# Post-norm gain moved into the output-projection evacuation for every layer, with paired residual updates on the Vector engine

A Trainium2 kernel in raw Bass, reviewed for correctness before it was run.

## The reference

~~~python
import jax, jax.numpy as jnp
from jax import lax
import numpy as np
D_MODEL = 1024
BATCH = 1
SEQ = 1024
DEPTH = 4
DEC_BATCH = 8
DEC_SEQ = 1
PAST_LEN = 1024
PAGE_SIZE = 128
N_MIXERS = 3
N_LAYERS_A = (DEPTH + 2) // 3
N_LAYERS_B = (DEPTH + 1) // 3
N_LAYERS_C = DEPTH // 3
NORM_EPS = 1e-6
LN_EPS = 1e-5
A_EXPAND = 2
D_A = A_EXPAND * D_MODEL
CHUNK = 128
A_GROUPS = 4
HEAD_DIM = 64
N_HEADS = D_MODEL // HEAD_DIM
N_KV_HEADS = N_HEADS // 8
Q_PER_KV = N_HEADS // N_KV_HEADS
WINDOW = 128
ROPE_THETA = 10000.0
D_RNN = D_MODEL
C_BLOCKS = 4
C_BLOCK_W = D_RNN // C_BLOCKS
CONV_W = 4
LRU_C = 8.0
kernel_name = 'hybrid_gmlp_swa_rglru_decode_step'
def rms_norm(x, g):
    xf = x.astype(jnp.float32)
    y = xf * lax.rsqrt(jnp.mean(xf * xf, axis=-1, keepdims=True) + NORM_EPS)
    return (y * g.astype(jnp.float32)).astype(x.dtype)
def layer_norm(x, g, b):
    xf = x.astype(jnp.float32)
    mu = jnp.mean(xf, axis=-1, keepdims=True)
    var = jnp.mean(jnp.square(xf - mu), axis=-1, keepdims=True)
    y = (xf - mu) * lax.rsqrt(var + LN_EPS)
    return (y * g.astype(jnp.float32) + b.astype(jnp.float32)).astype(x.dtype)
def rope(x, pos):
    half = HEAD_DIM // 2
    inv_freq = ROPE_THETA ** (-jnp.arange(half, dtype=jnp.float32) / half)
    ang = pos.astype(jnp.float32)[:, None] * inv_freq[None, :]
    cos = jnp.cos(ang)[:, None, :]
    sin = jnp.sin(ang)[:, None, :]
    xf = x.astype(jnp.float32)
    x1, x2 = xf[..., :half], xf[..., half:]
    return jnp.concatenate([x1 * cos - x2 * sin, x2 * cos + x1 * sin], axis=-1).astype(x.dtype)
def sink_softmax(scores, mask, sinks):
    s = jnp.where(mask, scores.astype(jnp.float32), -jnp.inf)
    sink = sinks.astype(jnp.float32)[..., None, None]
    m = jnp.maximum(jnp.max(s, axis=-1, keepdims=True), sink)
    e = jnp.exp(s - m)
    return e / (jnp.sum(e, axis=-1, keepdims=True) + jnp.exp(sink - m))
def mixer_a(h, w_in, ln_g, ln_b, w_s, b_s, w_out):
    bsz, t_len, _ = h.shape
    u, v, g = jnp.split(h @ w_in, 3, axis=-1)
    u = jax.nn.gelu(u)
    v = layer_norm(jax.nn.gelu(v), ln_g, ln_b)
    n_chunks = -(-t_len // CHUNK)
    pad = n_chunks * CHUNK - t_len
    vc = jnp.pad(v, ((0, 0), (0, pad), (0, 0))).reshape(bsz, n_chunks, CHUNK, A_GROUPS, D_A // A_GROUPS)
    causal = jnp.tril(jnp.ones((CHUNK, CHUNK), dtype=bool))
    ws = jnp.where(causal[None], w_s, 0.0)
    mixed = jnp.einsum('gts,bnsgc->bntgc', ws, vc) + b_s.T[None, None, :, :, None]
    mixed = mixed.reshape(bsz, n_chunks * CHUNK, D_A)[:, :t_len]
    out = (u * mixed * jax.nn.silu(g)) @ w_out
    return out, v
def project_b(h, w_in):
    bsz, t_len, _ = h.shape
    qd, kd = N_HEADS * HEAD_DIM, N_KV_HEADS * HEAD_DIM
    z = h @ w_in
    q = z[..., :qd].reshape(bsz, t_len, N_HEADS, HEAD_DIM)
    k = z[..., qd:qd + kd].reshape(bsz, t_len, N_KV_HEADS, HEAD_DIM)
    v = z[..., qd + kd:qd + 2 * kd].reshape(bsz, t_len, N_KV_HEADS, HEAD_DIM)
    g = z[..., qd + 2 * kd:]
    return q, k, v, g
def mixer_b_prompt(h, w_in, sinks, w_out):
    bsz, t_len, _ = h.shape
    q, k, v, g = project_b(h, w_in)
    pos = jnp.arange(t_len, dtype=jnp.int32)
    q, k = rope(q, pos), rope(k, pos)
    nb = t_len // WINDOW
    qb = q.reshape(bsz, nb, WINDOW, N_KV_HEADS, Q_PER_KV, HEAD_DIM)
    kb = k.reshape(bsz, nb, WINDOW, N_KV_HEADS, HEAD_DIM)
    vb = v.reshape(bsz, nb, WINDOW, N_KV_HEADS, HEAD_DIM)
    prev = lambda a: jnp.pad(a, ((0, 0), (1, 0), (0, 0), (0, 0), (0, 0)))[:, :-1]
    kk = jnp.concatenate([prev(kb), kb], axis=2)
    vv = jnp.concatenate([prev(vb), vb], axis=2)
    scores = jnp.einsum('bnqkgd,bnskd->bnkgqs', qb, kk) * (HEAD_DIM ** -0.5)
    blk = jnp.arange(nb)[:, None, None]
    qpos = blk * WINDOW + jnp.arange(WINDOW)[None, :, None]
    kpos = (blk - 1) * WINDOW + jnp.arange(2 * WINDOW)[None, None, :]
    mask = (kpos <= qpos) & (qpos - kpos <= WINDOW) & (kpos >= 0)
    p = sink_softmax(scores, mask[None, :, None, None], sinks.reshape(N_KV_HEADS, Q_PER_KV))
    o = jnp.einsum('bnkgqs,bnskd->bnqkgd', p.astype(vv.dtype), vv).reshape(bsz, t_len, N_HEADS * HEAD_DIM)
    out = (o * jax.nn.silu(g)) @ w_out
    keep = min(WINDOW, t_len)
    return out, k[:, t_len - keep:], v[:, t_len - keep:]
def mixer_b_sample(h, buf_k, buf_v, w_in, sinks, w_out):
    bsz, t_len, _ = h.shape
    wb = buf_k.shape[1]
    q, k, v, g = project_b(h, w_in)
    qpos = PAST_LEN + jnp.arange(t_len, dtype=jnp.int32)
    q, k = rope(q, qpos), rope(k, qpos)
    kk = jnp.concatenate([buf_k.astype(k.dtype), k], axis=1)
    vv = jnp.concatenate([buf_v.astype(v.dtype), v], axis=1)
    kpos = jnp.concatenate([PAST_LEN - wb + jnp.arange(wb, dtype=jnp.int32), qpos])
    qg = q.reshape(bsz, t_len, N_KV_HEADS, Q_PER_KV, HEAD_DIM)
    scores = jnp.einsum('btkgd,bskd->bkgts', qg, kk) * (HEAD_DIM ** -0.5)
    mask = (kpos[None, :] <= qpos[:, None]) & (qpos[:, None] - kpos[None, :] <= WINDOW)
    p = sink_softmax(scores, mask, sinks.reshape(N_KV_HEADS, Q_PER_KV))
    o = jnp.einsum('bkgts,bskd->btkgd', p.astype(vv.dtype), vv).reshape(bsz, t_len, N_HEADS * HEAD_DIM)
    out = (o * jax.nn.silu(g)) @ w_out
    keep = min(WINDOW, wb + t_len)
    return out, kk[:, wb + t_len - keep:], vv[:, wb + t_len - keep:]
def mixer_c(h, conv_buf, h0, pos, w_in, conv_w, conv_b, w_a, b_a, w_x, b_x, lam, w_out):
    bsz, t_len, _ = h.shape
    xr, g = jnp.split(h @ w_in, 2, axis=-1)
    xpad = jnp.concatenate([conv_buf.astype(xr.dtype), xr], axis=1)
    xc = conv_b + xpad[:, 0:t_len] * conv_w[0]
    for tap in range(1, CONV_W):
        xc = xc + xpad[:, tap:tap + t_len] * conv_w[tap]
    new_conv = xpad[:, t_len:]
    xblk = xc.reshape(bsz, t_len, C_BLOCKS, C_BLOCK_W)
    r = jax.nn.sigmoid(jnp.einsum('btnc,ncd->btnd', xblk, w_a).reshape(bsz, t_len, D_RNN) + b_a)
    i_gate = jax.nn.sigmoid(jnp.einsum('btnc,ncd->btnd', xblk, w_x).reshape(bsz, t_len, D_RNN) + b_x)
    log_a = -LRU_C * r.astype(jnp.float32) * jax.nn.softplus(-lam.astype(jnp.float32))
    a = jnp.exp(log_a)
    mult = jnp.sqrt(-jnp.expm1(2.0 * log_a))
    mult = jnp.where((pos == 0)[None, :, None], 1.0, mult)
    bterm = mult * (i_gate * xc).astype(jnp.float32)
    bterm = bterm.at[:, 0].add(a[:, 0] * h0.astype(jnp.float32))
    def combine(left, right):
        a1, b1 = left
        a2, b2 = right
        return a1 * a2, a2 * b1 + b2
    _, hs = lax.associative_scan(combine, (a, bterm), axis=1)
    out = (hs.astype(h.dtype) * jax.nn.silu(g)) @ w_out
    return out, new_conv, hs[:, -1]
def setup_inputs(seed: int = 0) -> dict:
    key = jax.random.key(seed)
    ks = jax.random.split(key, 32)
    f32 = jnp.float32
    def nrm(k, shape, scale):
        return jax.random.normal(k, shape, f32) * scale
    w_buf = min(WINDOW, PAST_LEN)
    qkvg = 2 * N_HEADS * HEAD_DIM + 2 * N_KV_HEADS * HEAD_DIM
    u = jax.random.uniform(ks[29], (N_LAYERS_C, D_RNN), f32, 0.9, 0.999)
    base = u ** (1.0 / LRU_C)
    c_lam = jnp.log(base) - jnp.log1p(-base)
    return {
        'x_prompt': nrm(ks[0], (BATCH, SEQ, D_MODEL), 1.0),
        'x_sample': nrm(ks[1], (DEC_BATCH, DEC_SEQ, D_MODEL), 1.0),
        'cache_b_k': nrm(ks[2], (N_LAYERS_B, DEC_BATCH, w_buf, N_KV_HEADS, HEAD_DIM), 1.0),
        'cache_b_v': nrm(ks[3], (N_LAYERS_B, DEC_BATCH, w_buf, N_KV_HEADS, HEAD_DIM), 1.0),
        'state_c_conv': nrm(ks[4], (N_LAYERS_C, DEC_BATCH, CONV_W - 1, D_RNN), 1.0),
        'state_c_h': nrm(ks[5], (N_LAYERS_C, DEC_BATCH, D_RNN), 0.5),
        'norm_pre': 1.0 + nrm(ks[6], (DEPTH, D_MODEL), 0.02),
        'norm_post': 1.0 + nrm(ks[7], (DEPTH, D_MODEL), 0.02),
        'a_w_in': nrm(ks[8], (N_LAYERS_A, D_MODEL, 3 * D_A), D_MODEL ** -0.5),
        'a_ln_g': 1.0 + nrm(ks[9], (N_LAYERS_A, D_A), 0.02),
        'a_ln_b': nrm(ks[10], (N_LAYERS_A, D_A), 0.02),
        'a_w_s': nrm(ks[11], (N_LAYERS_A, A_GROUPS, CHUNK, CHUNK), CHUNK ** -0.5),
        'a_b_s': 1.0 + nrm(ks[12], (N_LAYERS_A, A_GROUPS, CHUNK), 0.02),
        'a_w_out': nrm(ks[13], (N_LAYERS_A, D_A, D_MODEL), D_A ** -0.5),
        'b_w_in': nrm(ks[14], (N_LAYERS_B, D_MODEL, qkvg), D_MODEL ** -0.5),
        'b_sinks': nrm(ks[15], (N_LAYERS_B, N_HEADS), 1.0),
        'b_w_out': nrm(ks[16], (N_LAYERS_B, N_HEADS * HEAD_DIM, D_MODEL), (N_HEADS * HEAD_DIM) ** -0.5),
        'c_w_in': nrm(ks[17], (N_LAYERS_C, D_MODEL, 2 * D_RNN), D_MODEL ** -0.5),
        'c_conv_w': nrm(ks[18], (N_LAYERS_C, CONV_W, D_RNN), CONV_W ** -0.5),
        'c_conv_b': nrm(ks[19], (N_LAYERS_C, D_RNN), 0.02),
        'c_w_a': nrm(ks[20], (N_LAYERS_C, C_BLOCKS, C_BLOCK_W, C_BLOCK_W), C_BLOCK_W ** -0.5),
        'c_b_a': nrm(ks[21], (N_LAYERS_C, D_RNN), 0.02),
        'c_w_x': nrm(ks[22], (N_LAYERS_C, C_BLOCKS, C_BLOCK_W, C_BLOCK_W), C_BLOCK_W ** -0.5),
        'c_b_x': nrm(ks[23], (N_LAYERS_C, D_RNN), 0.02),
        'c_lam': c_lam,
        'c_w_out': nrm(ks[24], (N_LAYERS_C, D_RNN, D_MODEL), D_RNN ** -0.5),
    }
def reference(x_prompt, x_sample, cache_b_k, cache_b_v, state_c_conv, state_c_h,
              norm_pre, norm_post,
              a_w_in, a_ln_g, a_ln_b, a_w_s, a_b_s, a_w_out,
              b_w_in, b_sinks, b_w_out,
              c_w_in, c_conv_w, c_conv_b, c_w_a, c_b_a, c_w_x, c_b_x, c_lam, c_w_out):
    xp, xs = x_prompt, x_sample
    pos_p = jnp.arange(xp.shape[1], dtype=jnp.int32)
    pos_s = PAST_LEN + jnp.arange(xs.shape[1], dtype=jnp.int32)
    a_v_s = []
    b_kp, b_vp, b_ks, b_vs = [], [], [], []
    c_cp, c_hp, c_cs, c_hs = [], [], [], []
    for i in range(DEPTH):
        kind, j = i % N_MIXERS, i // N_MIXERS
        hp = rms_norm(xp, norm_pre[i])
        hs = rms_norm(xs, norm_pre[i])
        if kind == 0:
            yp, _ = mixer_a(hp, a_w_in[j], a_ln_g[j], a_ln_b[j], a_w_s[j], a_b_s[j], a_w_out[j])
            ys, vs = mixer_a(hs, a_w_in[j], a_ln_g[j], a_ln_b[j], a_w_s[j], a_b_s[j], a_w_out[j])
            a_v_s.append(vs)
        elif kind == 1:
            yp, kp, vp = mixer_b_prompt(hp, b_w_in[j], b_sinks[j], b_w_out[j])
            ys, ks_, vs_ = mixer_b_sample(hs, cache_b_k[j], cache_b_v[j], b_w_in[j], b_sinks[j], b_w_out[j])
            b_kp.append(kp); b_vp.append(vp); b_ks.append(ks_); b_vs.append(vs_)
        else:
            yp, cp, hlp = mixer_c(hp, jnp.zeros((hp.shape[0], CONV_W - 1, D_RNN), hp.dtype),
                                  jnp.zeros((hp.shape[0], D_RNN), jnp.float32), pos_p,
                                  c_w_in[j], c_conv_w[j], c_conv_b[j], c_w_a[j], c_b_a[j],
                                  c_w_x[j], c_b_x[j], c_lam[j], c_w_out[j])
            ys, cs, hls = mixer_c(hs, state_c_conv[j], state_c_h[j], pos_s,
                                  c_w_in[j], c_conv_w[j], c_conv_b[j], c_w_a[j], c_b_a[j],
                                  c_w_x[j], c_b_x[j], c_lam[j], c_w_out[j])
            c_cp.append(cp); c_hp.append(hlp); c_cs.append(cs); c_hs.append(hls)
        xp = xp + rms_norm(yp, norm_post[i])
        xs = xs + rms_norm(ys, norm_post[i])
    new_a_v_sample = jnp.stack(a_v_s)
    new_b_k_prompt = jnp.stack(b_kp)
    new_b_v_prompt = jnp.stack(b_vp)
    new_b_k_sample = jnp.stack(b_ks)
    new_b_v_sample = jnp.stack(b_vs)
    new_c_conv_prompt = jnp.stack(c_cp)
    new_c_h_prompt = jnp.stack(c_hp)
    new_c_conv_sample = jnp.stack(c_cs)
    new_c_h_sample = jnp.stack(c_hs)
    return (xp, xs, new_a_v_sample, new_b_k_prompt, new_b_v_prompt, new_b_k_sample, new_b_v_sample,
            new_c_conv_prompt, new_c_h_prompt, new_c_conv_sample, new_c_h_sample)
_drawn_inputs = setup_inputs
def setup_inputs(seed=0):
    import zlib
    import numpy as np
    out = dict(_drawn_inputs(seed))
    spreads = {}
    factors = {'a_ln_g': 2.811,
     'a_ln_b': 2.839,
     'a_b_s': 3.085,
     'b_sinks': 3.856,
     'c_b_a': 8.0,
     'c_b_x': 7.028}
    for name, (base, spread) in spreads.items():
        noise = np.random.default_rng([zlib.crc32(name.encode()), seed]).standard_normal(out[name].shape)
        drawn = base * np.exp(spread * noise) if base else spread * noise
        out[name] = __import__('jax').numpy.asarray(drawn.astype(out[name].dtype))
    for name, factor in factors.items():
        out[name] = (out[name] * factor).astype(out[name].dtype)
    return out
~~~

## The kernel before

This version passed the check below.

Parts that the change does not touch are left out, as marked.

~~~python
from contextlib import ExitStack
import numpy as np
import concourse.bass as bass
from concourse import mybir
F32 = mybir.dt.float32
F32R = mybir.dt.float32r
ALU = mybir.AluOpType
ACT = mybir.ActivationFunctionType
AX = mybir.AxisListType
P = 128
D = 1024
KT = D // P
T = 1024
NS = 8
NT = T + NS
CH = 3
CW = NT // CH
TILE = NT * 4
DA = 2048
MA = DA // P
NH, HD, NKV = 16, 64, 2
WIN = 128
NBLK = T // WIN
CONV = 4
NEG = -1e30
W_RING = 3
SCALE = HD ** -0.5
A_EARLY = 3
LAST = KT - 3
TRIPLE = ((0, 0), (1, 0), (2, 0), (0, 1), (0, 2), (1, 1), (2, 1), (1, 2), (2, 2))
SQ_RING = 15
X_PARTS = (4, 2, 2)
A_PLAIN = 6
A_PAIRS = (3 * MA - A_PLAIN) // 2
V_PAIRS = (MA - A_PLAIN) // 2
HT = KT // 2
HN = NT // 2
QW = HN // 2
N_OPS = 7
N_UNITS = (3 * MA + 2 * KT) * 2 + (2 * KT + 2 + KT) + (2 * KT + 4 + KT)
# ... lines 41 to 56 left out
PER_LAYER = {
# ... lines 58 to 75 left out
def build(nc, io):
    with ExitStack() as ctx:
        def sem(name):
            return ctx.enter_context(nc.semaphore(name))
        base = (nc.sbuf_base + 31) // 32 * 32
        W_AT = base
        X_AT = W_AT + 3 * 2 * 4096
        R_AT = [X_AT + KT * TILE, X_AT + KT * TILE + MA * TILE]
        S_AT = R_AT[1] + MA * TILE
        END = nc.sbuf_usable_end
# ... lines 86 to 123 left out
        ps = ctx.enter_context(nc.psum_tensor("ps", [P, 8, 512], F32))
# ... lines 125 to 141 left out
        for i, kind in enumerate("abca"):
            L = Layer()
            L.i, L.kind, L.j = i, kind, i // 3
            hreg = [0, 1, 0, 1][i]
            H_AT, O_AT = R_AT[hreg], R_AT[1 - hreg]
# ... lines 147 to 342 left out
        FIRST, SECOND = slice(0, HN), slice(HN, NT)
        PAIR_STARTS = (True, True, False, True, False, False, False)
        SUMS_AT = {"t1": (1, 2), "t3": (4, 6), "t2": (8, 10), "t4": (12, 14)}
        T_ORDER = (("t1", 0), ("t1", 1), ("t3", 0), ("t3", 1), ("t2", 0), ("t2", 1), ("t4", 0), ("t4", 1))
        T_PLACE = {"t1": (0, FIRST), "t3": (0, SECOND), "t2": (HT, SECOND), "t4": (HT, FIRST)}
# ... lines 348 to 378 left out
        V_ORDER = list(range(A_PLAIN)) + [m for p in range(V_PAIRS) for m in (A_PLAIN + 2 * p + 1, A_PLAIN + 2 * p)]
# ... lines 380 to 391 left out
        STEPS = 4 * NBLK
        LATE = 30
        HALF = KT // 2
        STEP_PIECES = {0: ((2, 0, KT),), 1: ((3, 0, HALF),), 2: ((3, HALF, KT), (4, 0, KT)),
# ... lines 396 to 416 left out
        def _(sp):
# ... lines 418 to 596 left out
            Y_GROUPS = ((0, 0, 4), (0, 4, 8), (1, 0, 4), (1, 4, 8), (2, 0, 4), (2, 4, 6), (2, 6, 8))
# ... lines 598 to 603 left out
        def _(pool):
# ... lines 605 to 618 left out
            LA, LB, LC, LZ = layers
            normals(LB)
        @block.tensor
        def _(pe):
            def product(slot, w, hi, lo, ready=None, free=None, between=None):
                for k in range(KT):
                    if ready is not None:
# ... lines 626 to 635 left out
                return mm
            def unit(w, slot, u, r, hi, lo, ready=None, free=None, between=None):
                pe.wait_ge(w_lo_done, weighed(u))
                if r >= 2:
                    pe.wait_ge(evac[slot], 3 * (r // 2))
                mm = product(slot, w, hi, lo, ready, free, between)
                if free is not None:
                    nc.tensor.drain().then_inc(result, 3)
                else:
                    mm.then_inc(result, 3)
            def piece_of(slot, u, ch, hi, lo, halfway=None):
                for k in range(KT):
                    if halfway is not None and k == KT // 2:
# ... lines 649 to 653 left out
            def unit_by_parts(u, r, hi, lo, spread=None):
                pe.wait_ge(w_lo_done, weighed(u))
                for ch in range(CH):
                    if spread is not None and ch == 1:
                        spread(2)
                    pe.wait_ge(evac[r % 2], 3 * (r // 2) - 2 + ch)
                    piece_of(r % 2, u, ch, hi, lo).then_inc(result, 1)
            def units(n, u, r, hi, lo, ready=None):
# ... lines 662 to 666 left out
            def post(L, c):
                if c:
                    pe.wait_ge(*L.yroot.at(c))
                pe.wait_ge(*summed(L, 1, c))
                pe.wait_ge(*squared(L, 2, c))
                nc.tensor.matmul(ps[:, 6, 0:CW], ones[:, :], ssq[:, part(c)], start=True, stop=False)
                nc.tensor.matmul(ps[:, 6, 0:CW], ones[:, :], rx[:, part(c)], start=False, stop=True).then_inc(L.yssq_mm.sem, 1)
            def last_triple(L, hi, lo):
                u, r = L.u1 - 3, L.r1 - 3
                def piece(j, c):
                    slot = triple_slot(j)
                    if c == 0:
                        pe.wait_ge(w_lo_done, weighed(u + j))
                    pe.wait_ge(evac[slot], 3 * (r // 2) + emptied(0, c) if j == 2 else 3 * ((r + j) // 2))
                    sum_inside = last and (j, c) == (1, 2)
                    piece_of(slot, u + j, c, hi, lo, (lambda: post(L, 1)) if sum_inside else None).then_inc(result, 1)
                last = L is layers[-1]
                for j, c in TRIPLE:
# ... lines 685 to 689 left out
            def first_pair(L, prev):
# ... lines 691 to 698 left out
                def square_sum(k, c):
# ... lines 700 to 702 left out
                    if k == 3:
                        if c == 1 and prev is not None:
                            pe.wait_ge(*prev.yroot.at(CH))
                        if c == 2:
                            pe.wait_ge(*L.root.at(1))
# ... lines 708 to 711 left out
                def spread_sum(c):
                    pe.wait_ge(*L.sq_copy.at(c + 1))
                    nc.tensor.matmul(ps[:, 7 - c % 2, 0:CW], ones[:, :], rx[:, part(c)], start=True, stop=True).then_inc(L.ssq_mm.sem, 1)
                if prev is None:
                    pe.wait_ge(w_first_low, 1)
                else:
                    pe.wait_ge(w_lo_done, weighed(u))
                for c in range(CH):
                    for j in range(2):
                        if r:
                            pe.wait_ge(evac[j], 3 * (r // 2) + (emptied(2, c) - 6 if j == triple_slot(2) else c - 2))
                    if c == 0:
                        for k in range(KT):
# ... lines 725 to 750 left out
            def layer_a(L):
# ... lines 752 to 756 left out
                def turn(m):
                    pe.wait_ge(*L.vst.at(m + 1))
                    pe.wait_ge(*L.mixed.at(m)) if not (m == 0) else pe.wait_ge(*L.stat.at(2 * CH))
                    for b in range(NBLK):
                        for half in range(2):
# ... lines 762 to 789 left out
                def bank_free(p, i):
                    turned = p == A_PAIRS - 1
                    if i == 0:
                        pe.wait_ge(*L.comb.at(4 * p - (1 if turned else 3))) if p else pe.wait_ge(evac[0], 3 * ((r + A_PLAIN) // 2))
                    elif i == 1:
                        pe.wait_ge(*L.comb.at(4 * p - (3 if turned else 1))) if p else pe.wait_ge(evac[1], 3 * ((r + A_PLAIN) // 2))
                    elif i == 2:
                        pe.wait_ge(*L.copied.at(3 * p + 1))
# ... lines 798 to 855 left out
            def layer_b(L):
# ... lines 857 to 867 left out
                def piece(p, first=0, end=KT):
# ... lines 869 to 871 left out
                    if first == 0:
                        if p >= 2:
                            pe.wait_ge(*L.piece_read.at(p - 1))
                        else:
                            pe.wait_ge(evac[0], 3 * ((r + 6) // 2))
                    for k in range(first, end):
                        for t, (wt, mv) in enumerate(((w_hi, L.h_hi), (w_hi, L.h_lo), (w_lo, L.h_hi))):
# ... lines 879 to 882 left out
                def scores(i):
# ... lines 884 to 886 left out
                    if i == 0:
                        pe.wait_ge(*L.kset.at(1))
                        pe.wait_ge(evac[0], 3 * ((r + 6) // 2))
                        pe.wait_ge(evac[1], 3 * ((r + 6) // 2))
                    else:
                        pe.wait_ge(*L.B.at(i))
# ... lines 893 to 911 left out
                def values(i):
# ... lines 913 to 925 left out
                    mm.then_inc(L.PV.sem, 1)
                def out_part(j, ch, ks):
                    w, slot = u + 18 + j, j % 2
                    for k in ks:
# ... lines 930 to 1005 left out
            def layer_c(L):
# ... lines 1007 to 1012 left out
                def gate_unit(n):
# ... lines 1014 to 1017 left out
                    for q in range(4):
                        slot = (first + q) % 2
                        pe.wait_ge(evac[slot], 3 * ((first + q) // 2))
                        for i in range(2):
                            for t, (wt, mv) in enumerate(((w_hi, L.xc_hi[:, i]), (w_hi, L.xc_lo[i]), (w_lo, L.xc_hi[:, i]))):
# ... lines 1023 to 1041 left out
                    layer_c(L)
            post(layers[-1], 2)
        @block.scalar
        def _(act):
            act.dma_start(g_pre[:], io["g_pre"]).then_inc(gains, 16)
            nc.scalar.preload_act_table_set("natural_log_exp_and_others")
            def w_high(u):
                if u < N_UNITS:
                    act.wait_ge(w_loaded[ring(u)], 16 * (ordinal[u] // W_RING + 1))
                    nc.scalar.activation(w_hi[:, ring(u)], w_raw[:, ring(u)], ACT.Copy).then_inc(w_hi_done, 1)
            def cross(prev, L):
                def out_squares(j, c):
                    slot = triple_slot(j)
                    if prev.kind == "a":
                        if j == 2:
                            act.wait_ge(result, triple_done(prev, j, c))
                            act.dma_start(x[:, 2:2 + A_EARLY, part(c)], prev.saved.rearrange("k p n -> p k n")[:, 2:2 + A_EARLY, part(c)]
                                          ).then_inc(x_own[c], 16)
                        act.wait_ge(*prev.acc_done.at(LAST + TRIPLE.index((j, c)) + 1))
                        src = prev.acc[:, LAST + j, part(c)]
                    else:
                        act.wait_ge(result, triple_done(prev, j, c))
                        src = ps[:, 3 * slot + c, 0:CW]
                    if j < 2 and (j, c) != (0, 0):
                        squares = [t for t in TRIPLE if t[0] < 2]
                        act.wait_ge(*summed(prev, *squares[squares.index((j, c)) - 1]))
                    nc.scalar.activation(rx[:, part(c)] if j == 2 else sq_own[:, :], src, ACT.Square).then_inc(prev.ysq_done.sem, 1)
                    if L is None:
                        nc.scalar.activation(src, src, ACT.Copy, scale=g_post[:, prev.i, LAST + j:LAST + j + 1])
                    if prev.kind != "a":
                        nc.scalar.activation(prev.acc[:, LAST + j, part(c)], src, ACT.Copy).then_inc(evac[slot], 1)
                def inverse_root(c, sums, signal, copies=1):
                    nc.scalar.activation(rx[:, part(c)], sums, ACT.Ln, scale=1.0 / (copies * D), bias=eps[:, 0:1])
                    nc.scalar.drain()
                    nc.scalar.activation(rx[:, part(c)], rx[:, part(c)], ACT.Exp, scale=-0.5).then_inc(signal.sem, 1)
                def root_post(c):
                    act.wait_ge(*prev.yssq_mm.at(c + 1))
                    inverse_root(c, ps[:, 6, 0:CW], prev.yroot)
                def copy_sums(c):
                    act.wait_ge(*L.sq_sum.at(c + 1))
                    nc.scalar.activation(rx[:, part(c)], ps[:, 7 - c % 2, 0:CW], ACT.Copy).then_inc(L.sq_copy.sem, 1)
                def root_pre(c):
                    act.wait_ge(*L.ssq_mm.at(c + 1))
                    inverse_root(c, ps[:, 7 - c % 2, 0:CW], L.root, 32)
                def tiles(c, ks):
                    for k in ks:
                        if prev is None:
                            act.wait_ge(x_in[c][k * X_PARTS[c] // KT], 16)
                        else:
                            act.wait_ge(*prev.x_new.at(KT * c + k + 1))
                        nc.scalar.activation(L.h_hi[:, k, part(c)], x[:, k, part(c)], ACT.Copy, scale=g_pre[:, L.i, k:k + 1]
                                             ).then_inc(L.hi_done.sem, 1)
                        n = KT * c + k - SQ_RING
                        if n >= 0:
                            act.wait_ge(*(L.sq_sum.at(n // KT + 1) if n % KT >= 4 else L.sq_used.at(n // KT + 1)))
                        nc.scalar.activation(square_place(L, c, k), x[:, k, part(c)], ACT.Square).then_inc(L.sq_done.sem, 1)
                if prev is not None:
                    nc.scalar.preload_act_table_set("natural_log_exp_and_others")
                if prev is None:
                    act.wait_ge(gains, 16)
                    act.wait_ge(setup, 1)
                    act.wait_ge(w_first, 16)
                    nc.scalar.activation(w_hi[:, 0, 0:4], w_raw[:, 0, 0:4], ACT.Copy).then_inc(w_first_high, 1)
                    tiles(0, range(0, 2))
                    act.wait_ge(w_loaded[0], 16)
                    nc.scalar.activation(w_hi[:, 0, 4:8], w_raw[:, 0, 4:8], ACT.Copy).then_inc(w_hi_done, 1)
                    tiles(0, range(2, 4))
                    w_high(1)
                    tiles(0, range(4, KT))
                else:
                    def h_tiles(c, ks):
                        if L is not None:
                            tiles(c, ks)
# ... lines 1115 to 1142 left out
                if L is not None:
                    if prev is None:
                        tiles(1, range(0, 6))
                        copy_sums(0)
                        tiles(1, range(6, 7))
                    w_high(L.u0 + 2)
                    tiles(1, range(7, KT))
                    root_pre(0)
                    tiles(2, range(0, 2))
                    copy_sums(1)
                    tiles(2, range(2, KT))
                    root_pre(1)
                    copy_sums(2)
                    if L.kind == "a":
                        act.wait_ge(*L.h_done.at(CH * KT))
                        if L.i:
                            act.wait_ge(*L.x_saved.at(16 * CH))
                        for k in range(HT):
                            nc.scalar.activation(x[:, k, :], x[:, k, :], ACT.Copy, scale=g_pre[:, L.i, k:k + 1]).then_inc(L.t_scaled.sem, 1)
                    root_pre(2)
                    w_high(L.u0 + 3)
            def x_back(L, tiles=range(KT)):
                for k in tiles:
                    act.dma_start(x[:, k, :], L.saved[k]).then_inc(L.x_back.sem, 16)
            def out_single(L, r):
                for m in range(LAST):
                    w_high(L.u1 - KT + m + 2)
                    act.wait_ge(result, 3 * (r + m + 1))
                    nc.scalar.activation(chunks(L.acc[:, m, :]), psum_result((r + m) % 2), ACT.Copy)
                    nc.scalar.drain().then_inc(evac[(r + m) % 2], 3)
                    act.wait_ge(*L.yssq_done.at(m)) if m else None
                    nc.scalar.activation(sqt[:], L.acc[:, m, :], ACT.Square).then_inc(L.ysq_done.sem, 1)
            def layer_a(L):
                def t_high(n):
                    name, j = T_ORDER[n]
                    act.wait_ge(*L.t_sum.at(SUMS_AT[name][j]))
                    if n == 6:
                        act.wait_ge(result, 3 * (L.r0 + A_PLAIN))
                    nc.scalar.activation(t_part(L, False, name, j), t_raw(name, j), ACT.Copy).then_inc(L.t_high.sem, 1)
                def gelu(n):
                    m = V_ORDER[n]
                    nc.scalar.activation(v_tile(L, m), v_tile(L, m), ACT.Gelu_apprx_tanh)
                    nc.scalar.drain().then_inc(L.act_done.sem, 1)
                def square(n):
                    if n:
                        act.wait_ge(*L.vsum_done.at(2 * n))
                    nc.scalar.activation(sqt[:], v_tile(L, V_ORDER[n]), ACT.Square).then_inc(L.vsq.sem, 1)
                def operand_high(s_):
                    p, i = divmod(s_, N_OPS)
                    if i in (0, 3, 5):
                        q = 2 * (p % 2) + (i == 5)
                        act.wait_ge(*L.raw_in[q].at(16 * (p // 2 + 1)))
                    else:
                        act.wait_ge(*L.wsum.at(4 * p + {4: 1, 1: 2, 2: 3, 6: 4}[i]))
                    if p:
                        act.wait_ge(*L.prod.at(N_OPS * (p - 1) + i + 1))
                    elif i in (1, 2):
                        act.wait_ge(*L.v_first.at(64))
                        act.wait_ge(*L.vsum_done.at(8))
                    else:
                        act.wait_ge(result, 3 * (L.r0 + (5 if i == 0 else A_PLAIN)))
                    nc.scalar.activation(L.op_hi[i][:], operand_raw(L, s_)[:], ACT.Copy).then_inc(L.op_high.sem, 1)
                def copy_first(p):
                    act.wait_ge(*L.prod.at(N_OPS * p + 1))
                    if p:
                        act.wait_ge(*L.comb.at(4 * p - 3))
                    else:
                        act.wait_ge(*L.t_low.at(8))
                    nc.scalar.activation(halves(L.partial[:]), banks(pair_bank(p, 0)), ACT.Copy).then_inc(L.copied.sem, 1)
                def copy_second(p):
                    m = p - V_PAIRS
# ... lines 1214 to 1222 left out
                    else:
                        act.wait_ge(*L.ug_done.at(m - 1))
                    nc.scalar.activation(halves(two[:, SECOND]), banks(pair_bank(p, 1)), ACT.Copy).then_inc(L.copied.sem, 1)
                def copy_third(p):
                    two = pair_tiles(L, p)[1]
                    act.wait_ge(*L.prod.at(N_OPS * p + 3))
                    nc.scalar.activation(halves(two[:, FIRST]), banks(pair_bank(p, 2)), ACT.Copy).then_inc(L.copied.sem, 1)
                def gates(m):
                    act.wait_ge(*L.scaled.at(2 * (V_PAIRS + m) + 2))
                    nc.scalar.activation(L.tmp[m % 2][0][:], L.tmp[m % 2][0][:], ACT.Gelu_apprx_tanh).then_inc(L.u_act.sem, 1)
                def silu(m):
                    act.wait_ge(*L.scaled.at(2 * (V_PAIRS + m) + 1))
                    nc.scalar.activation(L.tmp[m % 2][1][:], L.tmp[m % 2][1][:], ACT.Silu).then_inc(L.g_act.sem, 1)
                def gain(m):
                    vs = L.vstage[m % 2]
                    act.wait_ge(*L.normed.at(m + 1))
# ... lines 1239 to 1246 left out
                def read_sums(c):
                    act.wait_ge(*L.stat_mm.at(2 * c + 1))
                    nc.scalar.activation(L.mu[:, part(c)], ps[:, 6, 0:CW], ACT.Copy, scale=1.0 / DA).then_inc(L.stat.sem, 1)
                    act.wait_ge(*L.stat_mm.at(2 * c + 2))
                    nc.scalar.activation(L.rstd[:, part(c)], ps[:, 7, 0:CW], ACT.Copy, scale=1.0 / DA).then_inc(L.stat.sem, 1)
                def inverse_deviation():
                    nc.scalar.preload_act_table_set("natural_log_exp_and_others")
                    for c in range(CH):
                        act.wait_ge(*L.var_done.at(c + 1))
                        nc.scalar.activation(L.rstd[:, part(c)], L.rstd[:, part(c)], ACT.Ln, bias=eps[:, 1:2])
                        nc.scalar.drain()
                        nc.scalar.activation(L.rstd[:, part(c)], L.rstd[:, part(c)], ACT.Exp, scale=-0.5).then_inc(L.rstd_done.sem, 1)
                def high_part(m):
                    if m < KT:
# ... lines 1261 to 1336 left out
                gates(MA - 1)
                r = L.r0 + A_PLAIN
                def evacuate(m):
                    act.wait_ge(result, 3 * (r + m + 1))
                    nc.scalar.activation(chunks(L.acc[:, m, :]), psum_result(m % 2), ACT.Copy)
                    nc.scalar.drain().then_inc(evac[m % 2], 3)
                    w_high(L.u0 + 3 * MA + m + 2)
                evacuate(0)
                gain(MA - 1)
                evacuate(1)
                high(MA - 1)
                for m in range(2, KT - 1):
                    evacuate(m)
                    if m == 4:
                        for n in range(KT, KT + A_EARLY):
                            high_part(n)
                act.wait_ge(result, 3 * (r + KT))
                high_part(KT + A_EARLY)
                evacuate(KT - 1)
                for m in range(KT + A_EARLY + 1, MA):
                    high_part(m)
                act.dma_start(io["av"][L.j], v_new[:]).then_inc(L.vout.sem, 16)
                for m in range(LAST):
                    w_high(L.u1 - KT + m + 2)
                    act.wait_ge(*L.acc_done.at(m + 1))
                    act.wait_ge(*L.yssq_done.at(m)) if m else None
                    nc.scalar.activation(sqt[:], L.acc[:, m, :], ACT.Square).then_inc(L.ysq_done.sem, 1)
                    if L is layers[-1]:
                        nc.scalar.activation(L.acc[:, m, :], L.acc[:, m, :], ACT.Copy, scale=g_post[:, L.i, m:m + 1])
                act.wait_ge(*L.vout.at(16))
            def layer_b(L):
                def swap(src):
                    for a in range(4):
                        b = a ^ 1
                        rows, other = slice(32 * a, 32 * a + 32), slice(32 * b, 32 * b + 32)
                        act.dma_start(L.sw[rows, :], src(other)).then_inc(L.sw_done.sem, 16)
                act.wait_ge(*L.in_done.at(1))
                swap(lambda rows: L.kf[rows, :])
                def q_swap(j, m):
                    act.wait_ge(*L.in_done.at(j + 1))
                    act.wait_ge(*L.rotated.at(m))
                    swap(lambda rows: L.q[rows, m, :])
                def silu(j, m):
                    act.wait_ge(*L.in_done.at(j + 1))
                    nc.scalar.activation(L.gate[:, m, :], L.gate[:, m, :], ACT.Silu).then_inc(L.act_done.sem, 1)
                def unit_end(j):
                    is_q, m = piece_tile(3 * (j - 6))
                    if not is_q and m % 2:
                        silu(j - 1, m - 1)
                        silu(j, m)
                    w_high(L.u0 + j + 2)
                w_high(L.u0 + 4)
                act.wait_ge(*L.k_rot.at(1))
                q_swap(2, 0)
                w_high(L.u0 + 5)
                for kv in range(2):
# ... lines 1393 to 1415 left out
                def copies(i):
# ... lines 1417 to 1419 left out
                    nc.scalar.activation(L.pt[:, i % 2].rearrange("p s (h a n) -> p a (s h) n", a=2, n=HD),
                                         ps[:, 4:6, :].rearrange("p a (x n) -> p a x n", n=HD), ACT.Copy).then_inc(L.PC.sem, 1)
                def highs(i):
                    qd, n = divmod(i, NBLK)
# ... lines 1424 to 1449 left out
                act.wait_ge(*L.ssY.at(1))
                nc.scalar.activation(L.y_hi[:, :, T:NT], L.ys[:], ACT.Copy).then_inc(L.ssH.sem, 1)
                highs(STEPS - 1)
                act.wait_ge(consts, 16 * n_consts)
                nc.scalar.activation(layers[2].sp[:, 0], cvec[:, 7], ACT.Abs)
                nc.scalar.drain()
                nc.scalar.activation(layers[2].sp[:, 0], layers[2].sp[:, 0], ACT.Exp, scale=-1.0).then_inc(layers[2].sp_e.sem, 1)
                out_single(L, L.r0 + 2 * KT + 2)
            def layer_c(L):
                def y_high(m):
                    act.wait_ge(*L.y_done.at(m + 1))
                    nc.scalar.activation(L.y_hi[:, m, :], L.it[:, m % 2, :], ACT.Copy).then_inc(L.y_hi_done.sem, 1)
                def square_root(m):
                    nc.scalar.activation(L.rc[m % 2][:], L.rc[m % 2][:], ACT.Sqrt).then_inc(L.root2.sem, 1)
# ... lines 1464 to 1466 left out
                def conv_high(n):
                    act.wait_ge(*L.conv_done.at(2 * n + 2))
                    for t in range(2):
                        nc.scalar.activation(L.xc_hi[:, t, :], L.xc[:, 2 * n + t, :], ACT.Copy).then_inc(L.xh.sem, 1)
                def gate(m, q, dst, vec):
                    res = L.gate_result(m, q)
                    act.wait_ge(result, 3 * (res + 1))
                    nc.scalar.activation(chunks(dst[:, m % 2, :]), psum_result(res % 2), ACT.Sigmoid, bias=cvec[:, vec, m:m + 1])
                    nc.scalar.drain().then_inc(evac[res % 2], 3)
                for m in range(2, KT):
                    w_high(L.u0 + 2 + m)
# ... lines 1478 to 1531 left out
        def _(dve):
            V = nc.vector
# ... lines 1534 to 1543 left out
            def token_sum(L, name, q):
                src, minus = {"t1": ("t3", "t1"), "t3": ("t2", "t3"), "t2": ("t2", "t1"), "t4": ("t4", "t2")}[name]
                if name == "t1":
                    dve.wait_ge(*L.t_scaled.at(2 * q + 2))
                    V.tensor_tensor(t_raw(name, q), t_raw(src, q), t_raw(minus, q), ALU.subtract).then_inc(L.t_sum.sem, 1)
                else:
                    def row(of):
                        k0, cols = T_PLACE[of]
                        return x[:, k0 + q, cols]
                    V.scalar_tensor_tensor(row(name), row(src), g_pre[:, L.i, HT + q:HT + q + 1], row(minus),
                                           ALU.mult, ALU.subtract).then_inc(L.t_sum.sem, 1)
            def token_sums(L, name):
                for q in range(2 if name == "t1" else HT):
                    token_sum(L, name, q)
                V.drain()
            def cross(prev, L):
                def out_add(j, c):
                    if prev.kind == "a":
                        slot = triple_slot(j)
                        dve.wait_ge(result, triple_done(prev, j, c))
                        acc = prev.acc[:, LAST + j, part(c)]
                        V.tensor_tensor(acc, ps[:, 3 * slot + c, 0:CW], acc, ALU.add)
                        V.drain().then_inc(evac[slot], 1)
                        V.drain().then_inc(prev.acc_done.sem, 1)
                def out_sum(j, c):
                    dve.wait_ge(*squared(prev, j, c))
                    V.tensor_tensor(ssq[:, part(c)], ssq[:, part(c)], sq_own[:, :], ALU.add).then_inc(prev.yssq_done.sem, 1)
                    V.drain()
                def low(c, k):
                    if L is not None:
                        dve.wait_ge(*L.hi_done.at(KT * c + k + 1))
                        V.scalar_tensor_tensor(L.h_lo[:, k, part(c)], x[:, k, part(c)], g_pre[:, L.i, k:k + 1], L.h_hi[:, k, part(c)],
                                               ALU.mult, ALU.subtract).then_inc(L.h_done.sem, 1)
                def tiles(c, ks):
                    for k in ks:
                        if prev is not None:
                            if k == 0:
                                dve.wait_ge(*prev.yroot.at(c + 1))
                                dve.wait_ge(*prev.x_back.at(16 * (KT - A_EARLY if prev.kind == "a" else KT)))
                            if k == 2 and prev.kind == "a":
                                dve.wait_ge(x_own[c], 16 * (prev.j + 1))
                            if k % 2 == 0:
                                acc = prev.acc[:, k:k + 2, part(c)]
                                V.tensor_tensor(acc, acc, rx[:, part(c)].rearrange("p (o n) -> p o n", o=1).to_broadcast([P, 2, CW]),
                                                ALU.mult)
                                V.drain()
                            V.scalar_tensor_tensor(x[:, k, part(c)], prev.acc[:, k, part(c)], g_post[:, prev.i, k:k + 1],
                                                   x[:, k, part(c)], ALU.mult, ALU.add).then_inc(prev.x_new.sem, 1)
                            if L is not None and k == 0:
                                V.drain()
                            if k:
                                low(c, k - 1)
                            if k == KT - 1:
                                V.drain()
                                low(c, k)
                        else:
                            low(c, k)
                def last_tiles(c, first):
                    dve.wait_ge(*prev.yroot.at(c + 1))
                    acc = prev.acc[:, first:first + 4, part(c)]
                    V.tensor_tensor(acc, acc, rx[:, part(c)].rearrange("p (o n) -> p o n", o=1).to_broadcast([P, 4, CW]), ALU.mult)
                    V.drain()
                    if first == 0:
                        dve.wait_ge(*prev.x_back.at(16 * (KT - A_EARLY)))
                        dve.wait_ge(x_own[c], 16 * (prev.j + 1))
                    step = 2 if (c, first) == (CH - 1, 4) else 4
                    for k in range(first, first + 4, step):
                        ks = slice(k, k + step)
                        V.tensor_tensor(x[:, ks, part(c)], x[:, ks, part(c)], prev.acc[:, ks, part(c)], ALU.add
                                        ).then_inc(prev.x_new.sem, step)
                def last_cross():
                    out_add(0, 0)
                    w_low(prev.u1 - 1)
                    out_sum(0, 0)
                    out_add(1, 0)
                    out_sum(1, 0)
                    out_add(2, 0)
                    out_add(0, 1)
                    out_sum(0, 1)
                    last_tiles(0, 0)
                    out_add(0, 2)
                    out_sum(0, 2)
                    out_add(1, 1)
                    out_sum(1, 1)
                    last_tiles(0, 4)
# ... lines 1629 to 1636 left out
                def first_reads(c):
                    dve.wait_ge(*L.root.at(c + 1))
                    dve.wait_ge(result, pair_done(L.r0, 1, c))
                    for j in range(2):
                        V.tensor_tensor(L.first[j][:, part(c)], ps[:, 3 * j + c, 0:CW], rx[:, part(c)], ALU.mult).then_inc(evac[j], 1)
                if prev is None:
                    dve.wait_ge(w_first_high, 1)
# ... lines 1644 to 1693 left out
            def add_up(total, part, first):
                if first:
                    V.tensor_copy(total[:], part)
                else:
                    V.tensor_tensor(total[:], total[:], part, ALU.add)
            def read(out, slot, r):
                dve.wait_ge(result, 3 * r)
                V.tensor_tensor(chunks(out), psum_result(slot), chunks(rx[:]), ALU.mult)
                V.drain().then_inc(evac[slot], 3)
            def decay_constants(L):
                dve.wait_ge(*L.sp_e.at(1))
# ... lines 1705 to 1727 left out
            def yssq(L):
                for m in range(LAST):
                    w_low(L.u1 - KT + m + 2)
                    dve.wait_ge(*L.ysq_done.at(m + 1))
                    add_up(ssq, sqt[:], m == 0)
                    V.drain().then_inc(L.yssq_done.sem, 1)
                    if L.kind == "b" and m == 1:
                        decay_constants(layers[2])
            def layer_a(L):
# ... lines 1737 to 1763 left out
                def weight_sum(p, n):
# ... lines 1765 to 1775 left out
                    if n == 0:
                        V.tensor_tensor(L.wsums[w][:], two[:, 0:HT], two[:, HT:KT], ALU.add).then_inc(L.wsum.sem, 1)
                    if n == 1:
                        V.tensor_tensor(two[:, 0:HT], one[:, 0:HT], two[:, 0:HT], ALU.subtract).then_inc(L.wsum.sem, 1)
# ... lines 1780 to 1962 left out
                for m in range(LAST):
                    w_low(L.u1 - KT + m + 2)
                    dve.wait_ge(result, 3 * (r + m + 1))
                    V.tensor_tensor(chunks(L.acc[:, m, :]), psum_result(m % 2), chunks(L.acc[:, m, :]), ALU.add)
                    V.drain().then_inc(evac[m % 2], 3)
                    V.drain().then_inc(L.acc_done.sem, 1)
                    dve.wait_ge(*L.ysq_done.at(m + 1))
                    add_up(ssq, sqt[:], m == 0)
                    V.drain().then_inc(L.yssq_done.sem, 1)
            def layer_b(L):
                r = L.r0
# ... lines 1974 to 2025 left out
                def read_piece(p):
# ... lines 2027 to 2037 left out
                    if ch == 2:
                        V.drain().then_inc(L.in_done.sem, 1)
                        V.drain().then_inc(evac[j % 2], 3)
                def gate_silu(p):
                    dve.wait_ge(*L.gate_th.at(p - LATE + 1))
                    g = L.gate[:, 6 + p % 2, part(piece_part(p))]
                    V.scalar_tensor_tensor(g, L.th[p % 2][:], 1.0, g, ALU.add, ALU.mult).then_inc(L.gate_done.sem, 1)
                    V.drain()
                def maxima(i):
# ... lines 2047 to 2275 left out
INS = {
# ... lines 2277 to 2283 left out
OUTS = {
# ... lines 2285 to 2310 left out
def lay_out(i):
# ... lines 2312 to 2333 left out
    sink_s = np.tile(np.concatenate([sinks, np.zeros(NH, np.float32)])[:, None], (4, 2))
# ... lines 2335 to 2348 left out
def kernel(**inputs):
# ... lines 2350 to 2354 left out
    for name, shape in INS.items():
        arrays["in_" + name] = np.ascontiguousarray(laid[name])
        assert arrays["in_" + name].shape == shape, (name, arrays["in_" + name].shape, shape)
        io[name] = nc.dram_tensor("in_" + name, shape, F32, kind="ExternalInput").ap()
    for name, shape in OUTS.items():
        io[name] = nc.dram_tensor("out_" + name, shape, F32, kind="ExternalOutput").ap()
    io["x_save"] = nc.dram_tensor("x_save", (KT, P, NT), F32, kind="Internal").ap()
    io["v_save"] = nc.dram_tensor("v_save", (MA, P, NT), F32, kind="Internal").ap()
    io["y_save"] = nc.dram_tensor("y_save", (MA, P, NT), F32, kind="Internal").ap()
# ... lines 2364 to 2383 left out
~~~

## The change

The post-norm gain `g_post` is now applied on the Scalar engine while each output-projection tile is copied or rescaled, in all four layers rather than only the last. The sum of squares is still taken from the ungained values, so the RMS root is unchanged. The Vector engine's residual update then becomes one multiply by the root and one plain add per pair of tiles, in place of a `scalar_tensor_tensor` per tile. In `out_single` both the gained copy and the square read PSUM before the slot is released.

~~~diff
--- before.py
+++ after.py
@@ -1065,12 +1065,13 @@
                     if j < 2 and (j, c) != (0, 0):
                         squares = [t for t in TRIPLE if t[0] < 2]
                         act.wait_ge(*summed(prev, *squares[squares.index((j, c)) - 1]))
                     nc.scalar.activation(rx[:, part(c)] if j == 2 else sq_own[:, :], src, ACT.Square).then_inc(prev.ysq_done.sem, 1)
-                    if L is None:
-                        nc.scalar.activation(src, src, ACT.Copy, scale=g_post[:, prev.i, LAST + j:LAST + j + 1])
-                    if prev.kind != "a":
-                        nc.scalar.activation(prev.acc[:, LAST + j, part(c)], src, ACT.Copy).then_inc(evac[slot], 1)
+                    gain = g_post[:, prev.i, LAST + j:LAST + j + 1]
+                    if prev.kind == "a":
+                        nc.scalar.activation(src, src, ACT.Copy, scale=gain)
+                    else:
+                        nc.scalar.activation(prev.acc[:, LAST + j, part(c)], src, ACT.Copy, scale=gain).then_inc(evac[slot], 1)
                 def inverse_root(c, sums, signal, copies=1):
                     nc.scalar.activation(rx[:, part(c)], sums, ACT.Ln, scale=1.0 / (copies * D), bias=eps[:, 0:1])
                     nc.scalar.drain()
                     nc.scalar.activation(rx[:, part(c)], rx[:, part(c)], ACT.Exp, scale=-0.5).then_inc(signal.sem, 1)
@@ -1167,12 +1168,12 @@
             def out_single(L, r):
                 for m in range(LAST):
                     w_high(L.u1 - KT + m + 2)
                     act.wait_ge(result, 3 * (r + m + 1))
-                    nc.scalar.activation(chunks(L.acc[:, m, :]), psum_result((r + m) % 2), ACT.Copy)
+                    nc.scalar.activation(chunks(L.acc[:, m, :]), psum_result((r + m) % 2), ACT.Copy, scale=g_post[:, L.i, m:m + 1])
+                    act.wait_ge(*L.yssq_done.at(m)) if m else None
+                    nc.scalar.activation(chunks(sqt[:]), psum_result((r + m) % 2), ACT.Square).then_inc(L.ysq_done.sem, 1)
                     nc.scalar.drain().then_inc(evac[(r + m) % 2], 3)
-                    act.wait_ge(*L.yssq_done.at(m)) if m else None
-                    nc.scalar.activation(sqt[:], L.acc[:, m, :], ACT.Square).then_inc(L.ysq_done.sem, 1)
             def layer_a(L):
                 def t_high(n):
                     name, j = T_ORDER[n]
                     act.wait_ge(*L.t_sum.at(SUMS_AT[name][j]))
@@ -1360,10 +1361,9 @@
                     w_high(L.u1 - KT + m + 2)
                     act.wait_ge(*L.acc_done.at(m + 1))
                     act.wait_ge(*L.yssq_done.at(m)) if m else None
                     nc.scalar.activation(sqt[:], L.acc[:, m, :], ACT.Square).then_inc(L.ysq_done.sem, 1)
-                    if L is layers[-1]:
-                        nc.scalar.activation(L.acc[:, m, :], L.acc[:, m, :], ACT.Copy, scale=g_post[:, L.i, m:m + 1])
+                    nc.scalar.activation(L.acc[:, m, :], L.acc[:, m, :], ACT.Copy, scale=g_post[:, L.i, m:m + 1])
                 act.wait_ge(*L.vout.at(16))
             def layer_b(L):
                 def swap(src):
                     for a in range(4):
@@ -1574,31 +1574,29 @@
                         dve.wait_ge(*L.hi_done.at(KT * c + k + 1))
                         V.scalar_tensor_tensor(L.h_lo[:, k, part(c)], x[:, k, part(c)], g_pre[:, L.i, k:k + 1], L.h_hi[:, k, part(c)],
                                                ALU.mult, ALU.subtract).then_inc(L.h_done.sem, 1)
                 def tiles(c, ks):
-                    for k in ks:
-                        if prev is not None:
-                            if k == 0:
-                                dve.wait_ge(*prev.yroot.at(c + 1))
-                                dve.wait_ge(*prev.x_back.at(16 * (KT - A_EARLY if prev.kind == "a" else KT)))
-                            if k == 2 and prev.kind == "a":
-                                dve.wait_ge(x_own[c], 16 * (prev.j + 1))
-                            if k % 2 == 0:
-                                acc = prev.acc[:, k:k + 2, part(c)]
-                                V.tensor_tensor(acc, acc, rx[:, part(c)].rearrange("p (o n) -> p o n", o=1).to_broadcast([P, 2, CW]),
-                                                ALU.mult)
-                                V.drain()
-                            V.scalar_tensor_tensor(x[:, k, part(c)], prev.acc[:, k, part(c)], g_post[:, prev.i, k:k + 1],
-                                                   x[:, k, part(c)], ALU.mult, ALU.add).then_inc(prev.x_new.sem, 1)
-                            if L is not None and k == 0:
-                                V.drain()
-                            if k:
-                                low(c, k - 1)
-                            if k == KT - 1:
-                                V.drain()
-                                low(c, k)
-                        else:
+                    if prev is None:
+                        for k in ks:
                             low(c, k)
+                        return
+                    for k in ks[::2]:
+                        if k == 0:
+                            dve.wait_ge(*prev.yroot.at(c + 1))
+                            dve.wait_ge(*prev.x_back.at(16 * (KT - A_EARLY if prev.kind == "a" else KT)))
+                        if k == 2 and prev.kind == "a":
+                            dve.wait_ge(x_own[c], 16 * (prev.j + 1))
+                        acc = prev.acc[:, k:k + 2, part(c)]
+                        V.tensor_tensor(acc, acc, rx[:, part(c)].rearrange("p (o n) -> p o n", o=1).to_broadcast([P, 2, CW]), ALU.mult)
+                        V.drain()
+                        V.tensor_tensor(x[:, k:k + 2, part(c)], x[:, k:k + 2, part(c)], acc, ALU.add).then_inc(prev.x_new.sem, 2)
+                        if k:
+                            low(c, k - 2)
+                            low(c, k - 1)
+                        if k == KT - 2:
+                            V.drain()
+                            low(c, k)
+                            low(c, k + 1)
                 def last_tiles(c, first):
                     dve.wait_ge(*prev.yroot.at(c + 1))
                     acc = prev.acc[:, first:first + 4, part(c)]
                     V.tensor_tensor(acc, acc, rx[:, part(c)].rearrange("p (o n) -> p o n", o=1).to_broadcast([P, 4, CW]), ALU.mult)
~~~

## The check

The check is the build for the chip, then a run in the instruction-level simulator with its race detector on. The run must end, and the outputs must be finite and agree with the reference within bounds. The ways it can end:

A. it passes
B. a data race: two accesses to the same memory (SBUF, PSUM or DRAM) that nothing orders, a PSUM bank conflict among them
C. a semaphore race: a wait that different increments can meet, or an increment or clear that is not ordered with a wait and can change what the wait sees
D. deadlock or hang: instructions wait on each other for ever, whether the build finds the cycle, the simulator stops, or the run times out
E. NaN or inf turns up in an output or on the way
F. wrong values: finite, but they differ from the reference by more than the check allows
G. a read of memory that was never written or still holds another tile's data, or an access out of bounds
H. the build refuses the kernel: no space, an operand or instruction that the hardware rules do not allow, or a check of the builder such as low-precision accumulation
I. the chip stops the program with an error

## The review, before the run

**Arithmetic.** The update was `x + (acc*rx)*g_post`; it is now `x + (acc*g_post)*rx`.
- `out_squares` issues Square on `src` before the gained Copy.
- `layer_a` squares `L.acc[:, m, :]` before rescaling it.
- `out_single` squares PSUM, which is ungained.
- Tiles `m < LAST` (0 to 4) and `LAST + j` (5 to 7) each get the gain once, and the gain has left `tiles`. The final layer is unchanged, and `last_tiles` already expected gained `acc`.

**In-place scaling of `acc` (ACT) against the DVE multiply.** The new Copy carries no increment. DVE waits for `prev.yroot.at(c + 1)`. `inverse_root` puts `nc.scalar.drain()` between Ln and the signalling Exp. `root_post(c)` must follow every `out_squares(j, c)` in ACT order, because its sum needs those squares. The scaling therefore lands before the root is signalled. DVE's `out_add` into the same tile is closed by `acc_done`.

**`out_single`, slot release.** `evac` now comes after `yssq_done.at(m)`.
- Iteration m waits for DVE's sum of square m-1. That sum needs `ysq_done` from ACT iteration m-1 and `w_low` of a unit whose `w_high` ACT issued in iteration m-1.
- PE unit m+2 needs `evac` of m and `w_lo_done` of m+2. DVE issues that `w_low` at the start of its own iteration m.
- In layer B, `decay_constants` waits for `sp_e`, signalled before `out_single`.
- No cycle appears. The drain covers both PSUM reads, and `evac` still rises by 3 per unit.
- `sqt` is overwritten only after `yssq_done.at(m)`.

**`x_new`.** Four increments of 2 per chunk give 8, as before. ACT waits for `KT*c + k + 1`. An odd threshold is met when the pair finishes, which is late but safe. All increments come from DVE in order.

**`low`.** Each call waits for `hi_done`, which ACT raises only after `x_new`, so the read of `x` on DVE is ordered through ACT without the dropped drain.
- At k=2, 4, 6 the code runs lows (0,1), (2,3), (4,5), and then (6,7) at `KT - 2`. That is eight `h_done` per chunk.
- Lows run later relative to the x updates than before, so DVE's `hi_done` waits need no x update that DVE has not already issued.
- The multiply-to-add dependence on `acc` has its `V.drain()`.

**`x_own`, `x_back`.** The k=0 pair touches tiles 0 and 1. Tiles 2, 3 and 4 are touched from k=2 on, after `x_own[c]`.

**`rx` reuse.** `copy_sums(c)` needs squares of all eight x tiles, so it follows the last pair's multiply.

**Shapes.** `[P,2,CW]` matches on all three operands of the add. `chunks(sqt[:])` matches `psum_result`. Copy with a `[P,1]` scale already occurs elsewhere.

**Least trust: ACT's first read of `g_post`.** ACT used to read it only in layer 3, after `act.wait_ge(consts, 16 * n_consts)` in layer B. It now reads it at the end of layer 0, before that wait.
- The only gain load shown under `gains` is `g_pre`, so `g_post` probably arrives under `consts`.
- The old code read `g_post` on DVE in the layer 0 to 1 crossing, so DVE was ordered after the load by then.
- If DVE gets that ordering inside layer A, for instance where layer-norm or spatial constants are used, ACT inherits it through `acc_done` or `normed`.
- Layer A needs its own constants before the output projection, so this is likely, but the lines are not shown. If it is wrong, the result is a race between the load and ACT's read.

**Second doubt.** `ks[::2]` needs every DVE call of `tiles` with a previous layer to start even and have even length. An odd split would touch wrong tiles or run past tile 7. Those calls are hidden; whole or half chunks are the natural choice.

Chances: A 0.73, B 0.12, C 0.01, D 0.05, E 0.01, F 0.04, G 0.02, H 0.02, I 0.00.

Forecast: A

## The result

The version passed the check. It also gave the right result on a Trainium2 chip.

## Which parts matter

Each of these was run through the same check:

- the change without its part at lines 1069 to 1072 (from `if L is None:`) of the kernel before: passed the check
- the change without its part at lines 1171 to 1174 (from `nc.scalar.activation(chunks(L.acc[:, m, :]), psum_result((r + m) % 2),`) of the kernel before: passed the check
- the change without its part at lines 1578 to 1601 (from `for k in ks:`) of the kernel before: gave wrong values ("output 0 (1, 1024, 1024): relative error 3.120e-02 (under 2e-2 is asked for); farthest at (0, 616, 310): -4.0971808433532715 for -4.492391109466553 / output 1 (8, 1, 1024): relative error 2.400e-02 (under 2e-2 is asked for); farthest at (1, 0, 311): -0.011729240417480469 for -0.2340545654296875 / output 2 (2, 8, 1, 2048): relative error 1.831e-02 (under 2e-2 is asked for); farthest at (1, 2, 0, 778): 6.306336402893066 for 6.751343250274658")

## Why

**Each gain is applied once.** The old residual update multiplied by `g_post` in a `scalar_tensor_tensor`. The new one is a multiply by `rx` and a plain `V.tensor_tensor(x[:, k:k + 2, part(c)], x[:, k:k + 2, part(c)], acc, ALU.add)`. The gain now enters `acc` earlier.
- In layers b and c, tiles 0 to 4 get it in `out_single`. In a layers they get it in the now unconditional Copy in `layer_a`.
- Tiles 5 to 7 get it in `out_squares`.

In all three places the Square comes from ungained data, so the RMS root is the same.

**What the part runs decide.** With the `tiles` part left out, the gain is applied on ACT and again on DVE in layers 0 to 2. Output 0 then misses by 3.120e-02 and output 1 by 2.400e-02, against 2e-2. The move therefore needs its DVE half.

The other two runs show less. Without the `out_squares` part, tiles 5 to 7 of layers 0 to 2 get no gain. Without the `out_single` part, tiles 0 to 4 of layers b and c get none. Both passed. `norm_post` is `1.0 + nrm(ks[7], (DEPTH, D_MODEL), 0.02)`, so a missing gain is about a two per cent error on part of a residual term. The pass does not prove those gains are present; reading the code does.

**ACT's in-place scaling against DVE's multiply.** The Copy in the "a" branch raises nothing. DVE waits for `prev.yroot.at(c + 1)`. The root for chunk c needs the square of `(2, c)`, which ACT raises just before that tile's Copy. `inverse_root` then runs Ln, `nc.scalar.drain()` and the signalling Exp, so the scaled `acc` has landed.

**Slot release in `out_single`.** Both PSUM reads precede `nc.scalar.drain().then_inc(evac[(r + m) % 2], 3)`. If the increment had stayed between the Copy and the Square, PE could have refilled the slot while ACT squared it (not run). The wait on `yssq_done.at(m)` now stands before the release. It needs DVE's sum for tile m-1, whose `ysq_done` ACT has already raised; the `w_low` call in front of that sum is for a unit whose `w_high` ACT issued in iteration m-1.

**Counts on `x_new`.** Four pairs add 2 each, giving 8 per chunk, and ACT waits for `KT * c + k + 1`. Had the increment stayed at 1, chunk 0 would hang (not run). In trip k=4, DVE would reach `low(c, 3)` with `x_new` at 3. That call waits for ACT's fourth `hi_done`, which needs `x_new` at 4, and only the add of trip k=6, later in DVE's own stream, could raise it.

**Reads of `x` in `low`.** `hi_done` for a tile follows ACT's wait on `x_new` for that tile, so the dropped drain at k=0 is not needed. The multiply and the add on `acc` keep a `V.drain()` between them.

**ACT's earlier read of `g_post`.** ACT now reads it at the end of layer 0, before the only `act.wait_ge(consts, 16 * n_consts)` shown. The race detector found nothing, so some order exists; the line that gives it is left out above.

**Not settled.** The `layer_a` part was not left out alone. DVE's calls to `tiles` with a previous layer are not shown, so the even split is supported by the passing run rather than by a line.

## On a chip

The version also gave the right result on a Trainium2 chip, so what stays open is repetition and timing: that result does not show that every interleaving is safe. The Trainium skill's PSUM page says that two engines on one bank and quadrant at once get wrong data and error 1004, so the `evac` release after both ACT reads is one line on which a chip run depends.

## The review in hindsight

The forecast of A was right. The step that the part runs bear on most was the audit that each tile gets the gain once: "Tiles `m < LAST` (0 to 4) and `LAST + j` (5 to 7) each get the gain once, and the gain has left `tiles`." The run that kept the DVE multiply as well gave wrong values, which confirms that the DVE half has to move with the ACT half.

The slot-release argument and the `x_new` count were also sound, though the first leans on the body of `w_low` and the second on DVE's calls to `tiles`, which are left out above. The place given least trust, ACT's first read of `g_post`, was a fair doubt. It could not be closed from the lines shown, and the race detector closed it.

One real gap remains. The review put 0.04 on F without asking how large a gain error the check can see. `norm_post` is not among the rescaled inputs in `factors`, so its spread stays at 0.02. Two runs that drop the gain on some tiles passed. A pass is therefore weak evidence that no tile lost its gain, and the size of the gains hints at that before any run.

## What to carry to other kernels

When a per-channel factor moves from one engine's step to another's, list every tile and layer and count how often the factor is applied: the run that applied it twice failed, while two runs that left it out on some tiles passed. Compare the factor's spread in the inputs with the check's bound before taking a pass as proof that the factor is there. When a second reader is put on a PSUM slot, check that the release comes after both reads, since the Trainium skill's PSUM page says overlapping engines on one bank and quadrant corrupt data.
